# A change to a kernel

A Trainium2 kernel in raw Bass. Each change is traced through the code before it is run; then its result is given, and at the end why.

## The inputs

From the reference program:

~~~python
D_MODEL = 1024
BATCH = 1
SEQ = 256
DEPTH = 2
DEC_BATCH = 8
DEC_SEQ = 16
PAST_LEN = 256
CHUNK = 64
N_META = 16
HEAD_DIM = 64
N_HEADS_A = D_MODEL // (2 * HEAD_DIM)
N_HEADS_B = D_MODEL // (2 * HEAD_DIM)
N_KV_B = 2
GROUP_B = N_HEADS_B // N_KV_B
WINDOW = 128
WINDOW_CHUNKS = WINDOW // CHUNK
Q_BLOCK = 128
D_FF = 2816
N_EXPERTS = 8
TOP_K = 2
MOE_FF = 1408
EPS = 1e-6
NEG = -1e30
WIDTH_A = N_HEADS_A * HEAD_DIM
WIDTH_B = N_HEADS_B * HEAD_DIM
KV_WIDTH_B = N_KV_B * HEAD_DIM
OFF_QA = 0
OFF_KA = OFF_QA + WIDTH_A
OFF_VA = OFF_KA + WIDTH_A
OFF_FA = OFF_VA + WIDTH_A
OFF_QB = OFF_FA + N_HEADS_A
OFF_KB = OFF_QB + WIDTH_B
OFF_VB = OFF_KB + KV_WIDTH_B
IN_COLS = OFF_VB + KV_WIDTH_B
N_DENSE = (DEPTH + 1) // 2
N_MOE = DEPTH // 2
kernel_name = 'hybrid_fox_swa_stream_step'
_drawn_inputs = setup_inputs
def setup_inputs(seed: int = 0) -> dict:
    key = jax.random.key(seed)
    ks = jax.random.split(key, 28)
    f32 = jnp.float32
    def nrm(k, shape, scale=1.0):
        return jax.random.normal(k, shape, f32) * scale
    swa_rows = min(WINDOW, PAST_LEN)
    return {
        'x_prompt': nrm(ks[0], (BATCH, SEQ, D_MODEL)),
        'x_sample': nrm(ks[1], (DEC_BATCH, DEC_SEQ, D_MODEL)),
        'cache_fox_k': nrm(ks[2], (DEPTH, DEC_BATCH, PAST_LEN, N_HEADS_A, HEAD_DIM)),
        'cache_fox_v': nrm(ks[3], (DEPTH, DEC_BATCH, PAST_LEN, N_HEADS_A, HEAD_DIM)),
        'cache_fox_logf': jax.nn.log_sigmoid(2.0 + nrm(ks[4], (DEPTH, DEC_BATCH, PAST_LEN, N_HEADS_A))),
        'cache_swa_k': nrm(ks[5], (DEPTH, DEC_BATCH, swa_rows, N_KV_B, HEAD_DIM)),
        'cache_swa_v': nrm(ks[6], (DEPTH, DEC_BATCH, swa_rows, N_KV_B, HEAD_DIM)),
        'meta_tokens': nrm(ks[7], (N_META, D_MODEL)),
        'g_attn': 1.0 + nrm(ks[8], (DEPTH, D_MODEL), 0.05),
        'w_in': nrm(ks[9], (DEPTH, D_MODEL, IN_COLS), D_MODEL ** -0.5),
        'b_f': 2.0 + nrm(ks[10], (DEPTH, N_HEADS_A), 0.1),
        'qn_a': 1.0 + nrm(ks[11], (DEPTH, HEAD_DIM), 0.05),
        'kn_a': 1.0 + nrm(ks[12], (DEPTH, HEAD_DIM), 0.05),
        'qn_b': 1.0 + nrm(ks[13], (DEPTH, HEAD_DIM), 0.05),
        'kn_b': 1.0 + nrm(ks[14], (DEPTH, HEAD_DIM), 0.05),
        'sinks': nrm(ks[15], (DEPTH, N_HEADS_B)),
        'w_out': nrm(ks[16], (DEPTH, D_MODEL, D_MODEL), D_MODEL ** -0.5),
        'g_ffn': 1.0 + nrm(ks[17], (DEPTH, D_MODEL), 0.05),
        'w_gate': nrm(ks[18], (N_DENSE, D_MODEL, D_FF), D_MODEL ** -0.5),
        'w_up': nrm(ks[19], (N_DENSE, D_MODEL, D_FF), D_MODEL ** -0.5),
        'w_down': nrm(ks[20], (N_DENSE, D_FF, D_MODEL), D_FF ** -0.5),
        'w_router': nrm(ks[21], (N_MOE, D_MODEL, N_EXPERTS), D_MODEL ** -0.5),
        'b_router': nrm(ks[22], (N_MOE, N_EXPERTS), 0.01),
        'we_gate': nrm(ks[23], (N_MOE, N_EXPERTS, D_MODEL, MOE_FF), D_MODEL ** -0.5),
        'we_up': nrm(ks[24], (N_MOE, N_EXPERTS, D_MODEL, MOE_FF), D_MODEL ** -0.5),
        'we_down': nrm(ks[25], (N_MOE, N_EXPERTS, MOE_FF, D_MODEL), MOE_FF ** -0.5),
    }
def setup_inputs(seed=0):
    import zlib
    import numpy as np
    out = dict(_drawn_inputs(seed))
    spreads = {}
    factors = {'sinks': 2.748}
    for name, (base, spread) in spreads.items():
        noise = np.random.default_rng([zlib.crc32(name.encode()), seed]).standard_normal(out[name].shape)
        drawn = base * np.exp(spread * noise) if base else spread * noise
        out[name] = jnp.asarray(drawn.astype(out[name].dtype))
    for name, factor in factors.items():
        out[name] = (out[name] * factor).astype(out[name].dtype)
    return out
~~~

## The kernel

This version passes the check below. Parts that the changes do not touch are left out, as marked.

~~~python
from contextlib import ExitStack
import numpy as np
import concourse.bass as bass
from concourse import mybir
ALU = mybir.AluOpType
ACT = mybir.ActivationFunctionType
F32 = mybir.dt.float32
F32R = mybir.dt.float32r
U32 = mybir.dt.uint32
I32 = mybir.dt.int32
AX_X = mybir.AxisListType.X
P = 128
DEPTH = 2
# ... lines 14 to 16 left out
NMETA, SEQ = 16, 256
TP = NMETA + SEQ
BS, TSEQ = 8, 16
TSM = BS * TSEQ
T = TP + TSM
PAST = 256
CHUNK = 64
H = 8
NPAIR = 4
# ... lines 26 to 41 left out
QT = [(0, NMETA), (NMETA, 128), (NMETA + 128, 128), (TP, TSM)]
# ... lines 43 to 55 left out
DA, DB, DM, DS = 0, 144, 144 + 256, 144 + 256 + NMETA
NDIST = DS + 2 * 256
TRI = NMETA + 128
def shape_tables():
# ... lines 60 to 65 left out
    t = np.arange(TP)
    negtri = -1.0 * (p[:, None] <= np.arange(TRI + TP)[None, :] - TRI)
    b, q = p // TSEQ, p % TSEQ
# ... lines 69 to 74 left out
    def prompt_dist(rows, keys):
        ok = (chunk[keys][None] <= chunk[rows][:, None]) & (chunk[keys][None] >= chunk[rows][:, None] - 2)
        return np.where(ok, np.abs(rows[:, None] - keys[None]), BIG)
# ... lines 78 to 86 left out
    negslope = np.zeros((P, NPAIR, 4), f)
    for j in range(NPAIR):
# ... lines 89 to 93 left out
    bmask = (np.arange(TSM)[:, None] // TSEQ == np.arange(64)[None, :] // 2 % BS).astype(f)
# ... lines 95 to 114 left out
def unit_plan():
    units = []
    for l in range(DEPTH):
        for kind in ("swa", "fox"):
            for pr in range(NPAIR):
                for s in range(2):
                    units.append(dict(l=l, kind=kind, pr=pr, what="sample", h2=0, s=s, rows=128,
                                      keys=384 if kind == "fox" else 256, d0=DS + 256 * s))
                units[-1]["last_sample"] = True
                if l < DEPTH - 1:
                    units.append(dict(l=l, kind=kind, pr=pr, what="meta", h2=0, q0=0, k0=0, rows=64, keys=NMETA, d0=DM,
                                      tiles=[(0, 0, NMETA)]))
                for h2 in range(2):
                    units.append(dict(l=l, kind=kind, pr=pr, what="prompt", h2=h2, q0=16, k0=0, rows=128, keys=144, d0=DA,
                                      tiles=[(1, 16, P), (0, 0, NMETA)]))
                    if kind == "fox":
                        units.append(dict(l=l, kind=kind, pr=pr, what="prompt", h2=h2, q0=144, k0=0, rows=128, keys=TP,
                                          tiles=[(1, 16, P), (2, 144, P), (0, 0, NMETA)]))
                    else:
                        units.append(dict(l=l, kind=kind, pr=pr, what="prompt", h2=h2, q0=144, k0=16, rows=128, keys=256,
# ... lines 135 to 137 left out
    for n, u in enumerate(units):
        u["n"], u["g"], u["ki"] = n, g, of_kind[u["kind"]]
# ... lines 140 to 142 left out
UNITS = unit_plan()
BY_LAYER = [[u for u in UNITS if u["l"] == l] for l in range(DEPTH)]
NG = 2 * NPAIR
NCOL = NPAIR * 3 + 1
# ... lines 147 to 173 left out
def build(nc, xT, params, w_vf, w_col, w_o, w_gu, w_d, w_egu, w_ed0, w_ed1, w_r, ck_fox, cv_fox, clf,
          ck_swa, cv_swa, tables, o_kfox, o_vfox, o_lf, o_kswa, o_vswa, o_y):
    with ExitStack() as ctx:
        def sb(name, shape, dt=F32):
            return ctx.enter_context(nc.sbuf_tensor(name, shape, dt))
        def sem(name):
            return ctx.enter_context(nc.semaphore(name))
        bank = [ctx.enter_context(nc.psum_tensor(f"bank{i}", [P, 512], F32)) for i in range(8)]
        c_rows = nc.dram_tensor("c_rows", [TM, D], F32).ap()
        nf_rows = nc.dram_tensor("nf_rows", [DEPTH, H, TP], F32).ap()
# ... lines 184 to 204 left out
        nf_smp = sb("nf_smp", [P, 2, 384])
        eps_ms = nf_smp[:, :, :].rearrange("p s k -> p (s k)")[:, 0:T]
# ... lines 207 to 209 left out
        sq = sb("sq", [P, 2, T])
        rt = sb("rt", [P, 2, T])
        rs = sb("rs", [P, 2, T])
        sqsum = rt[:, 1, :]
# ... lines 214 to 221 left out
        (qk, qbd, v_tok, vb_tok, NFp, NFs, clf_sb, lbd, kc, vc, ksw, vsw, nf_pmt, osm) = ([None] * DEPTH for _ in range(14))
        for l in range(DEPTH):
# ... lines 224 to 228 left out
            NFp[l], _o = place(f"NFp{l}", _o, [P, TP])
# ... lines 230 to 232 left out
            kc[l], _o = place(f"kc{l}", _o, [P, 2048])
            vc[l], _o = place(f"vc{l}", _o, [P, 2048])
            ksw[l], _o = place(f"ksw{l}", _o, [P, 1024])
            vsw[l], _o = place(f"vsw{l}", _o, [P, 1024])
            nf_pmt[l], _o = place(f"nf_pmt{l}", _o, [P, 2 * TP])
# ... lines 238 to 266 left out
        gcol = sb("gcol", [P, 8])
        slot_of = sb("slot_of", [P, NT, E, 2], F32R)
        empty = sb("empty", [P, E])
        slot_tok = sb("slot_tok", [P, 2 * E], U32)
        gidx = sb("gidx", [P, 1], U32)
        didx = sb("didx", [P, 1], U32)
        cnt = sb("cnt", [1, 8])
        cnt_i = sb("cnt_i", [1, 2], I32)
        def table(name, *dims):
            o, n = TO[name]
            v = tab[:, o:o + n]
            if len(dims) == 2:
                v = v.rearrange("p (a b) -> p a b", a=dims[0])
            return v
        ident, pm, ones, mean = (table(x) for x in ("ident", "pm", "ones", "mean"))
        negtri = table("negtri")
        negones = negtri[:, TRI + P:TRI + 2 * P]
        newtri, cmask = table("newtri"), table("cmask")
        mmask = table("mmask")
        smask = table("smask", 2, P)
        dist = table("dist")
        negslope = table("negslope", NPAIR, 4)
        bmask, tris, iota = table("bmask"), table("tris"), table("iota")
        first, tokid, tok2 = table("first"), table("tokid"), table("tok2")
        raw_full = [sem(f"raw_full{i}") for i in range(RAW)]
        moe_full = [sem(f"moe_full{i}") for i in range(MRAW)]
        hi_ready, lo_ready, piece_done = sem("hi_ready"), sem("lo_ready"), sem("piece_done")
        aH_ready, aL_ready, yH_ready = sem("aH_ready"), sem("aL_ready"), sem("yH_ready")
        htmp_ready, hH_ready = sem("htmp_ready"), sem("hH_ready")
        xTH_ready, xTL_ready, mTH_ready, mTL_ready = (sem(x) for x in ("xTH_ready", "xTL_ready", "mTH_ready", "mTL_ready"))
        x_loaded = [sem(f"x_loaded{k}") for k in range(KD)]
        tab0_loaded, tab_loaded = sem("tab0_loaded"), sem("tab_loaded")
        em_ready, sqe_ready, us_ready, gs_ready = sem("em_ready"), sem("sqe_ready"), sem("us_ready"), sem("gs_ready")
        act_passed, dve_passed, pool_passed = sem("act_passed"), sem("dve_passed"), sem("pool_passed")
        tab2_loaded, eps_ready, lz_zeroed = sem("tab2_loaded"), sem("eps_ready"), sem("lz_zeroed")
        kc_loaded, vc_loaded, clf_loaded = sem("kc_loaded"), sem("vc_loaded"), sem("clf_loaded")
        va_copied, vb_copied, pe_in, pe_exp = sem("va_copied"), sem("vb_copied"), sem("pe_in"), sem("pe_exp")
        ctk_copied = sem("ctk_copied")
        par_loaded = sem("par_loaded")
        swc_loaded = sem("swc_loaded")
        gains_ready = sem("gains_ready")
        sq_ready, sq_used, mean_done = sem("sq_ready"), sem("sq_used"), sem("mean_done")
        root_ready, recip_ready, a_ready = sem("root_ready"), sem("recip_ready"), sem("a_ready")
        za_ready, ze_ready, zl_ready, logf_ready = (sem(x) for x in ("za_ready", "ze_ready", "zl_ready", "logf_ready"))
        lbd_ready, nf_done, nf_copied = sem("lbd_ready"), sem("nf_done"), sem("nf_copied")
        colroot_ready, colrecip_ready, col_done = sem("colroot_ready"), sem("colrecip_ready"), sem("col_done")
        qbd_zeroed, qbd_ready = sem("qbd_zeroed"), sem("qbd_ready")
        out_done = sem("out_done")
        scores_ready, biased, max_ready, negmax_ready = (sem(x) for x in (
            "scores_ready", "biased", "max_ready", "negmax_ready"))
        exp_ready, den_ready, recipd_ready, norm_ready = (sem(x) for x in (
            "exp_ready", "den_ready", "recipd_ready", "norm_ready"))
# ... lines 319 to 325 stand in the diff
        ctT_done, ctk_stored = sem("ctT_done"), sem("ctk_stored")
        logits_done, memv_ready, pos_done, route = sem("logits_done"), sem("memv_ready"), sem("pos_done"), sem("route")
        cnt_ready = sem("cnt_ready")
        oneh_ready, oneh_used, sidx_ready = sem("oneh_ready"), sem("oneh_used"), sem("sidx_ready")
        iota_ready, empty_ready = sem("iota_ready"), sem("empty_ready")
        gidx_ready, didx_ready, xg_loaded, xgT_done = (sem(x) for x in ("gidx_ready", "didx_ready", "xg_loaded", "xgT_done"))
        msilu_ready, mh_ready, mhT_done = sem("msilu_ready"), sem("mh_ready"), sem("mhT_done")
        my_copied, my_stored = ([sem(f"{x}{hf}") for hf in range(2)] for x in ("my_copied", "my_stored"))
        y12_loaded = [[sem(f"y12_loaded{hf}{x}") for x in range(NT)] for hf in range(2)]
        hT_done, y_half, y_ready, y_out = (sem(x) for x in ("hT_done", "y_half", "y_ready", "y_out"))
        SB = [4, 5, 6, 2]
        block = ctx.enter_context(nc.Block())
        last_of_g = {u["g"]: u["n"] for u in UNITS if u.get("last")}
        last_sample_of_g = {u["g"]: u["n"] for u in UNITS if u.get("last_sample")}
        def pair_tile(g):
            return (g + NPAIR) % NG
        after_sample = {u["n"]: u["g"] for u in UNITS if u.get("last_sample")}
        after_last = {u["n"]: u["g"] for u in UNITS if u.get("last")}
        def sink_col(u, t=None):
            x = 4 * u["pr"] + (2 if u["what"] == "meta" else 3 if u["what"] == "sample" else u["h2"])
            if t is None:
                return par[0:u["rows"], PC["sink"] + x:PC["sink"] + x + 1]
# ... lines 348 to 353 stand in the diff
        def landing(p):
            m = p - AT["moe"]
            if m >= 0 and m % MRAW >= RAW:
                return raw_more[:, m % MRAW - RAW, 0:WIDTH[p]]
            return raw[:, (AT["moe"] + m % MRAW if m >= 0 else p) % RAW, 0:WIDTH[p]]
        def split_high(p, it=None, per=0):
            w, m = WIDTH[p], p - AT["moe"]
            if m >= 0:
                nc.scalar.wait_ge(moe_full[m % MRAW], count(16 * (m // MRAW + 1), it, 16 * (per // MRAW)))
            else:
                nc.scalar.wait_ge(raw_full[p % RAW], count(16 * (p // RAW + 1), it, 16 * (per // RAW)))
            if p >= SPL:
                nc.scalar.wait_ge(piece_done, count(p - SPL + 1, it, per))
            nc.scalar.activation(WH[:, p % SPL, 0:w], landing(p), ACT.Copy).then_inc(hi_ready, 1)
        def split_low(p, it=None, per=0):
            w = WIDTH[p]
            nc.vector.wait_ge(hi_ready, count(p + 1, it, per))
            nc.vector.tensor_tensor(WL[:, p % SPL, 0:w], landing(p), WH[:, p % SPL, 0:w].bitcast(F32),
                                    ALU.subtract).then_inc(lo_ready, 1)
        def piece(p, n):
            return (WH[:, p % SPL, 0:WIDTH[p]].rearrange("p (a b) -> p a b", a=n),
                    WL[:, p % SPL, 0:WIDTH[p]].rearrange("p (a b) -> p a b", a=n))
        @block.sync
        def _(sp):
            def load(src, p, it=None, per=0):
                if p >= RAW:
                    sp.wait_ge(lo_ready, count(p - RAW + 1, it, per))
                sp.dma_start(raw[:, p % RAW, 0:WIDTH[p]], src).then_inc(raw_full[p % RAW], 16)
            def load_x(k):
                sp.dma_start(hT[:, k, :], xT[:, k, :]).then_inc(x_loaded[k], 16)
            load_x(0)
            load_x(1)
            for l in range(DEPTH):
                for i in range(4):
                    load(w_vf[l, i], AT["v", l] + i)
                    if l == 0 and i == 0:
                        for k in range(2, KD):
                            load_x(k)
                    if l == 0 and i == 1:
                        sp.dma_start(tab[:, 0:NTAB_NORM], tables[:, 0:NTAB_NORM]).then_inc(tab0_loaded, 16)
                    if l == 0 and i == 2:
                        sp.dma_start(tab[:, NTAB_NORM:NTAB_ATT], tables[:, NTAB_NORM:NTAB_ATT]).then_inc(tab_loaded, 16)
                if l:
                    sp.wait_ge(h_added2, KD * l)
                sp.dma_start(clf_sb[l][:, :, :].rearrange("p c n -> p (c n)"), clf[l]).then_inc(clf_loaded, 16)
                for x in range(NCOL):
                    load(w_col[l, x], AT["col", l] + x)
                    if x == 6:
                        sp.dma_start(ksw[l][:, :], ck_swa[l]).then_inc(swc_loaded, 16)
                        sp.dma_start(vsw[l][:, :], cv_swa[l]).then_inc(swc_loaded, 16)
                        sp.dma_start(kc[l][:, :], ck_fox[l, 0]).then_inc(kc_loaded, 16)
                        sp.dma_start(vc[l][:, :], cv_fox[l, 0]).then_inc(vc_loaded, 16)
                    if l == 0 and x == 4:
                        sp.dma_start(tab[:, NTAB_ATT:NTAB], tables[:, NTAB_ATT:NTAB]).then_inc(tab2_loaded, 16)
                        sp.dma_start(wr[:, :, :].rearrange("p k e -> p (k e)"), w_r[:, :]).then_inc(tab2_loaded, 16)
                for m in range(RAW):
                    load(w_o[l, m], AT["wo", l] + m)
                sp.wait_ge(nf_copied, 2 * l + 2)
# ... lines 412 to 432 stand in the diff
                    for x in range(2 * LOOP0):
                        load(w_gu[x], AT["gu"] + x)
                    with sp.Fori(0, (LOOP1 - LOOP0) // CBODY) as i:
                        for x in range(2 * LOOP0, 2 * LOOP0 + 2 * CBODY):
                            load(w_gu[bass.ds(i * (2 * CBODY) + x, 1)].rearrange("o p n -> (o p) n"), AT["gu"] + x,
                                 i, 2 * CBODY)
                    for x in range(2 * LOOP1, 2 * FCH):
                        load(w_gu[x], AT["gu"] + x)
                    for x in range(2 * KD):
                        load(w_d[x], AT["down"] + x)
            def load_moe(src, m, it=None):
                p = AT["moe"] + m
                if m >= MRAW:
                    sp.wait_ge(lo_ready, count(p - MRAW + 1, it, MPER))
                elif m >= RAW:
                    sp.wait_ge(piece_done, AT["moe"])
                else:
                    sp.wait_ge(lo_ready, p - RAW + 1)
                sp.dma_start(landing(p), src).then_inc(moe_full[m % MRAW], 16)
            def load_expert(e, x, n):
                if x % MPER < 16:
                    src = w_egu[bass.ds(e * 16 + x % MPER, 1)].rearrange("o p n -> (o p) n")
                else:
                    m, hf = DOWN[x - 16]
                    src = (w_ed1 if hf else w_ed0)[bass.ds(e * 4 + m, 1)].rearrange("o p n -> (o p) n")
                load_moe(src, x, n)
            for x in range(MPRE):
                load_moe(w_egu[x], x)
            for i, (t0, r) in enumerate(TT):
                sp.wait_ge(ctk_copied, 2 * i + 2)
                sp.dma_start(c_rows[P * i:P * i + P, :], ctk[0:r, i, :]).then_inc(ctk_stored, 16)
            sp.wait_ge(cnt_ready, 1)
            most = sp.value_load(cnt_i[0:1, 0:1], min_val=0, max_val=T)
            with sp.Fori(0, MAXR) as r:
                with sp.If(most > r * P):
                    with sp.Fori(0, E - 1) as e:
                        for x in range(MPRE, MPER):
                            load_expert(e, x, r * E + e)
                        for x in range(MPER, MPER + MPRE):
                            load_expert(e + 1, x, r * E + e)
                    for x in range(MPRE, MPER):
                        load_expert(E - 1, x, r * E + (E - 1))
                    with sp.If(most > r * P + P):
                        for x in range(MPER, MPER + MPRE):
                            load_expert(0, x, r * E + (E - 1))
                    with sp.Else():
                        for hf in range(2):
                            sp.wait_ge(my_stored[hf], (r * E + E) * 16)
                            for x in range(NT):
                                sp.dma_start(y12[hf][:, x, :], y_rows[hf][1 + 2 * P * x:1 + 2 * P * (x + 1), :].rearrange(
                                    "(t w) d -> t (w d)", w=2)).then_inc(y12_loaded[hf][x], 16)
        @block.gpsimd
        def _(pool):
            def sum_squares(l, w):
                i0 = l * SQ_PER_LAYER + (KD + NCOL) * w
                for k in range(1, KD):
                    pool.wait_ge(sq_ready, i0 + k + 1)
                    if k == 1:
                        nc.gpsimd.tensor_tensor(sqsum, sq[:, i0 % 2, :], sq[:, (i0 + 1) % 2, :], ALU.add).then_inc(sq_used, 2)
                    else:
                        pool.wait_ge(sq_used, i0 + k)
                        nc.gpsimd.tensor_tensor(sqsum, sqsum, sq[:, (i0 + k) % 2, :], ALU.add).then_inc(sq_used, 1)
            for l in range(DEPTH):
# ... lines 496 to 511 left out
                def add_eps(x):
# ... lines 513 to 515 left out
                    nc.gpsimd.tensor_tensor(sq[:, i % 2, :], sq[:, i % 2, :], eps_ms, ALU.add).then_inc(sqe_ready, 1)
                add_eps(0)
                add_eps(1)
                for x, c in enumerate(COLS):
# ... lines 520 to 525 left out
                    if c < 4 or c > 8:
                        dst = qbd[l][:, c if c < 4 else c - 5, :].rearrange("p (b h q) -> p b h q", b=BS, h=2)
                        for h2 in range(2):
                            last = nc.gpsimd.tensor_copy(
                                dst[64 * h2:64 * h2 + 64, :, h2, :],
                                qk[l][64 * h2:64 * h2 + 64, c, TP:T].rearrange("p (b q) -> p b q", b=BS))
# ... lines 532 to 537 left out
                for u in BY_LAYER[l]:
                    n, rows, keys = u["n"], u["rows"], u["keys"]
                    pool.wait_ge(recipd_ready, n + 1)
                    nc.gpsimd.tensor_scalar(prob[0:rows, n % 4, 0:keys], prob[0:rows, n % 4, 0:keys],
# ... lines 542 to 587 left out
        def _(pe):
# ... lines 589 to 615 left out
            def scores(u):
                n, l, pr, rows, keys = u["n"], u["l"], u["pr"], u["rows"], u["keys"]
                S = bank[SB[n % 4]]
                fox = u["kind"] == "fox"
                qc, kk = (pr, 4 + pr) if fox else (9 + pr, 8)
                if n >= 4:
                    pe.wait_ge(exp_ready, n - 3)
                if u["what"] == "prompt":
                    h0, q0, k0 = 64 * u["h2"], u["q0"], u["k0"]
                    last = mm(S[0:rows, 0:keys], qk[l][h0:h0 + 64, qc, q0:q0 + rows], qk[l][h0:h0 + 64, kk, k0:k0 + keys],
                              start=True, stop=True)
                elif u["what"] == "meta":
                    for h2 in range(2):
                        h0 = 64 * h2
                        last = mm(S[32 * h2:32 * h2 + 32, 0:keys], qk[l][h0:h0 + 64, qc, 0:32], qk[l][h0:h0 + 64, kk, 0:keys],
                                  start=True, stop=True)
                else:
                    s = u["s"]
                    past = PAST if fox else 128
                    d = pr if fox else 4 + pr
                    if fox:
                        pe.wait_ge(kc_loaded, 16 * (l * NPAIR + pr + 1))
# ... lines 638 to 640 left out
                    mm(S[:, past:past + P], qbd[l][:, d, 128 * s:128 * s + 128], qk[l][:, kk, TP:T], start=True, stop=True)
                    for b4 in range(4):
                        b = 4 * s + b4
                        keysT = kc[l][:, 256 * b:256 * b + 256] if fox else ksw[l][:, 128 * b:128 * b + 128]
                        last = mm(S[32 * b4:32 * b4 + 32, 0:past], qbd[l][:, d, 32 * b:32 * b + 32], keysT,
                                  start=True, stop=True, tile_position=(0, 32 * b4))
                last.then_inc(scores_ready, 1)
            def transposes(u):
                n, rows, keys = u["n"], u["rows"], u["keys"]
# ... lines 650 to 653 left out
                tiles = u["tiles"] if u["what"] != "sample" else [(None, c, P) for c in range(0, keys, P)]
# ... lines 655 to 658 left out
            def av(u):
                n, l, pr, rows, keys = u["n"], u["l"], u["pr"], u["rows"], u["keys"]
                fox = u["kind"] == "fox"
                pe.wait_ge(probT_copied, n + 1)
                if u["g"] and u["g"] != UNITS[n - 1]["g"]:
                    pe.wait_ge(s_copied, u["g"])
                if u["g"] and UNITS[n - 1].get("last_sample"):
# ... lines 666 to 668 left out
                c0 = 128 * pr if fox else 0
                if u["what"] != "sample":
                    for h2 in ((0, 1) if u["what"] == "meta" else (u["h2"],)):
                        h0, cols, x0 = 64 * h2, rows, 0
                        if u["what"] == "meta":
                            cols, x0 = NMETA, 32 * h2
# ... lines 675 to 678 left out
                else:
                    s = u["s"]
                    nk = 3 if fox else 2
                    if fox:
                        pe.wait_ge(vc_loaded, 16 * (l * NPAIR + pr + 1))
                    mm(bank[1][:, 128 * s:128 * s + 128], pT[:, P * (nk - 1):P * nk], values[:, 3, c0:c0 + 128],
                       start=True, stop=False)
                    for i in range(nk - 1):
                        for b4 in range(4):
                            b = 4 * s + b4
                            vals = vc[l][:, (2 * b + i) * 128:(2 * b + i) * 128 + 128] if fox else vsw[l][:, 128 * b:128 * b + 128]
# ... lines 690 to 692 left out
                last.then_inc(av_done, 1)
# ... lines 694 to 698 left out
            for l in range(DEPTH):
# ... lines 700 to 722 left out
                def head_mean(x):
# ... lines 724 to 729 left out
                    mm(bank[4 + x % 2][:, 0:T], pm, sq[:, i % 2, :], start=True, stop=True).then_inc(sq_used, 1)
# ... lines 731 to 744 left out
                for i, (t0, r) in enumerate(QT[:3]):
                    last = mm(bank[6][0:H, 0:TP], lf[0:r, i, :], negtri[0:r, TRI - t0:TRI - t0 + TP], start=(i == 0), stop=(i == 2))
# ... lines 747 to 769 left out
                pe.wait_ge(y_copied, (l + 1) * NG)
                pe.wait_ge(s_copied, (l + 1) * NG)
# ... lines 772 to 918 left out
        def _(act):
            A = nc.scalar.activation
            def square(i, src):
                if i >= 2:
                    act.wait_ge(sq_used, i - 1)
                A(sq[:, i % 2, :], src, ACT.Square).then_inc(sq_ready, 1)
# ... lines 925 to 941 left out
            for l in range(DEPTH):
# ... lines 943 to 957 left out
                def head_root(x):
# ... lines 959 to 961 left out
                    A(rt[:, x % 2, :], bank[4 + x % 2][:, 0:T], ACT.Sqrt).then_inc(colroot_ready, 1)
# ... lines 963 to 969 left out
                def exps(u):
                    n, rows, keys = u["n"], u["rows"], u["keys"]
# ... lines 972 to 977 left out
                    A(prob[0:rows, n % 4, 0:keys], bank[SB[n % 4]][0:rows, 0:keys], ACT.Exp, bias=nm,
                      accum_out=small[0:rows, 8 + n % 4:9 + n % 4]).then_inc(exp_ready, 1)
                def copy_T(u):
                    n, rows, keys = u["n"], u["rows"], u["keys"]
                    act.wait_ge(probT_done, n + 1)
                    if n >= 3:
                        act.wait_ge(av_done, n - 2)
                    PT = bank[7 if n % 2 else 3]
                    nk = (keys - NMETA if keys % P else keys) // P
# ... lines 987 to 989 left out
                    if keys % P:
                        w = keys % P
                        last = A(probT[0:w, n % 3, nk * P:nk * P + rows], PT[0:w, nk * P:nk * P + rows], ACT.Copy)
                    last.then_inc(probT_copied, 1)
                def copy_samples(g):
                    act.wait_ge(av_done, last_sample_of_g[g] + 1)
                    A(osm[l][:, :], bank[1][:, 0:256], ACT.Copy).then_inc(osm_copied, 1)
                def take_samples(g):
                    act.wait_ge(osT_done, g + 1)
                    smp = bank[1][:, 256:512].rearrange("p (b h q) -> p b h q", b=BS, h=2)
                    for h2 in range(2):
                        last = A(aH[l][64 * h2:64 * h2 + 64, pair_tile(g), TP:T].rearrange("p (b q) -> p b q", b=BS),
                                 smp[64 * h2:64 * h2 + 64, :, h2, :], ACT.Copy)
                    last.then_inc(sH_ready, 1)
                def take_prompt(g):
                    act.wait_ge(av_done, last_of_g[g] + 1)
                    t0 = 0 if l < DEPTH - 1 else NMETA
                    A(aH[l][:, pair_tile(g), t0:TP], bank[0][:, t0:TP], ACT.Copy).then_inc(yH_ready, 1)
# ... lines 1008 to 1026 left out
                if l % 2 == 0:
                    act.wait_ge(mean_done, 3)
                    A(rt[:, 0, :], bank[6][:, 0:T], ACT.Sqrt, bias=eps_col[:, 0:1]).then_inc(root_ready, 1)
                    def chunk(c, it=None):
# ... lines 1031 to 1033 left out
                        A(sq[:, c % 2, :], sq[:, c % 2, :], ACT.Silu).then_inc(silu_ready, 1)
# ... lines 1035 to 1114 left out
        def _(dve):
# ... lines 1116 to 1130 left out
            for l in range(DEPTH):
                for x, nm in enumerate(("qn_a", "qn_b")):
                    V.tensor_scalar(gq[:, x:x + 1], par[:, PC[nm]:PC[nm] + 1], HD ** -0.5, None, ALU.mult)
                V.tensor_scalar(nsink[:, :], par[:, PC["sink"]:PC["sink"] + 16], -1.0, None, ALU.mult).then_inc(gains_ready, 1)
                dve.wait_ge(gains_ready, l + 1)
                v = AT["v", l]
                for i in range(3):
                    split_low(v + i + SPL)
                if l == 0:
                    dve.wait_ge(lz_zeroed, 2)
                dve.wait_ge(root_ready, 2 * l + 1)
                V.reciprocal(rsc[:, :, :], rtc[:, :, :]).then_inc(recip_ready, 1)
                dve.wait_ge(recip_ready, 2 * l + 1)
                dve.wait_ge(piece_done, v + 4)
                bf = par[:, PC["b_f"]:PC["b_f"] + H]
                for i, (t0, r) in enumerate(QT):
                    rest = H * HD - VHALF
                    by = rsc[0:r, i, 0:1]
                    V.scalar_tensor_tensor(lz[0:r, i, :], bank[4 + i][0:r, rest + P:VHALF], by, bf[0:r, :], ALU.mult, ALU.add)
                    V.tensor_scalar(v_tok[l][0:r, i, VHALF:], bank[4 + i][0:r, 0:rest], by, None, ALU.mult)
                    V.tensor_scalar(vb_tok[l][0:r, i, :], bank[4 + i][0:r, rest:rest + P], by, None, ALU.mult).then_inc(vb_copied, 1)
                split_low(v + 3 + SPL)
                dve.wait_ge(vb_copied, 4 * (l + 1))
                V.scalar_tensor_tensor(le[:, :, :], lz[:, :, :], -1.0, lz[:, :, :], ALU.mult, ALU.max).then_inc(za_ready, 1)
                dve.wait_ge(zl_ready, l + 1)
                V.scalar_tensor_tensor(lf[:, :, :], lz[:, :, :], 0.0, le[:, :, :], ALU.min, ALU.subtract).then_inc(logf_ready, 1)
                dve.wait_ge(logf_ready, l + 1)
                V.tensor_tensor(lbd[l][:, :].rearrange("p (j b h) -> p j b h", j=NPAIR, b=BS),
                                bmask.rearrange("p (j b h) -> p j b h", j=NPAIR, b=BS),
                                lf[:, 3, :].rearrange("p (j h) -> p j h", j=NPAIR).unsqueeze(2).to_broadcast([P, NPAIR, BS, 2]),
                                ALU.mult).then_inc(lbd_ready, 1)
                for x in range(-1, NCOL):
                    if x + 1 < NCOL:
                        split_low(AT["col", l] + x + 1 + SPL)
                    if x < 0:
                        dve.wait_ge(mean_done, 2 if l == 0 else 5)
                        V.tensor_scalar(eps_ms, bank[6][:, 0:T], EPS, EPS * EPS, ALU.mult, ALU.add).then_inc(em_ready, 1)
                        continue
                    c = COLS[x]
                    i = l * NCOL + x
                    dve.wait_ge(colroot_ready, i + 1)
                    V.reciprocal(rs[:, x % 2, :], rt[:, x % 2, :]).then_inc(colrecip_ready, 1)
                    dve.wait_ge(colrecip_ready, i + 1)
                    g = (gq[:, 0:1] if c < 4 else par[:, PC["kn_a"]:PC["kn_a"] + 1] if c < 8 else
                         par[:, PC["kn_b"]:PC["kn_b"] + 1] if c == 8 else gq[:, 1:2])
                    V.scalar_tensor_tensor(qk[l][:, c, :], bank[x % 4][:, 0:T], g, rs[:, x % 2, :],
                                           ALU.mult, ALU.mult).then_inc(col_done, 1)
                dve.wait_ge(nf_done, 2 * l + 1)
                V.tensor_copy(NFp[l][0:H, :], bank[6][0:H, 0:TP]).then_inc(nf_copied, 1)
                dve.wait_ge(nf_done, 2 * l + 2)
                V.tensor_copy(NFs[l][0:64, :], bank[7][0:64, 0:384]).then_inc(nf_copied, 1)
                if l == 0:
                    dve.wait_ge(tab2_loaded, 32)
                def add_bias(u):
                    n, rows, keys = u["n"], u["rows"], u["keys"]
# ... lines 1186 to 1203 stand in the diff
                        V.scalar_tensor_tensor(S[0:rows, 0:keys], dist[0:rows, u["d0"]:u["d0"] + keys],
                                               negslope[0:rows, u["pr"], col:col + 1], S[0:rows, 0:keys],
                                               ALU.mult, ALU.add).then_inc(biased, 1)
                def add_mask(u):
                    n, rows, keys = u["n"], u["rows"], u["keys"]
                    S = bank[SB[n % 4]]
                    dve.wait_ge(nf_added, u["ki"] + 1)
                    w = min(keys, P)
                    m = dict(prompt=cmask, meta=mmask[0:rows, :], sample=smask[:, u.get("s", 0), :])[u["what"]]
                    V.tensor_tensor(S[0:rows, keys - w:keys], S[0:rows, keys - w:keys], m, ALU.add).then_inc(biased, 1)
                def row_max(u):
                    n, rows, keys = u["n"], u["rows"], u["keys"]
                    S = bank[SB[n % 4]]
                    dve.wait_ge(biased, n + 1)
                    if u["kind"] == "fox":
                        V.tensor_reduce(small[0:rows, 4 + n % 4:5 + n % 4], S[0:rows, 0:keys], AX_X, ALU.max,
                                        negate=True).then_inc(negmax_ready, 1)
                    else:
                        V.tensor_reduce(small[0:rows, n % 4:n % 4 + 1], S[0:rows, 0:keys], AX_X, ALU.max,
                                        negate=True).then_inc(max_ready, 1)
                def max_with_sink(u):
                    n, rows = u["n"], u["rows"]
                    dve.wait_ge(max_ready, u["ki"] + 1)
                    V.tensor_tensor(small[0:rows, 4 + n % 4:5 + n % 4], small[0:rows, n % 4:n % 4 + 1],
                                    nsink_col(u), ALU.min).then_inc(negmax_ready, 1)
                def add_sink(u):
                    n, rows = u["n"], u["rows"]
                    dve.wait_ge(exp_ready, n + 1)
                    V.tensor_tensor(small[0:rows, 20 + n % 4:21 + n % 4], small[0:rows, 8 + n % 4:9 + n % 4],
                                    small[0:rows, 16 + n % 4:17 + n % 4], ALU.add).then_inc(den_ready, 1)
                def reciprocal(u):
                    n, rows = u["n"], u["rows"]
                    x = 8 if u["kind"] == "fox" else 20
                    if u["kind"] == "fox":
                        dve.wait_ge(exp_ready, n + 1)
                    else:
                        dve.wait_ge(den_ready, u["ki"] + 1)
                    V.reciprocal(small[0:rows, 12 + n % 4:13 + n % 4], small[0:rows, x + n % 4:x + n % 4 + 1]
                                 ).then_inc(recipd_ready, 1)
                def take_samples(g):
                    dve.wait_ge(sH_ready, g + 1)
                    smp = bank[1][:, 256:512].rearrange("p (b h q) -> p b h q", b=BS, h=2)
                    for h2 in range(2):
                        hs = slice(64 * h2, 64 * h2 + 64)
                        last = V.tensor_tensor(aL[l][hs, pair_tile(g), TP:T].rearrange("p (b q) -> p b q", b=BS), smp[hs, :, h2, :],
                                               aH[l][hs, pair_tile(g), TP:T].bitcast(F32).rearrange("p (b q) -> p b q", b=BS),
                                               ALU.subtract)
                    last.then_inc(s_copied, 1)
                def take_prompt(g):
                    dve.wait_ge(yH_ready, g + 1)
                    t0 = 0 if l < DEPTH - 1 else NMETA
                    V.tensor_tensor(aL[l][:, pair_tile(g), t0:TP], bank[0][:, t0:TP], aH[l][:, pair_tile(g), t0:TP].bitcast(F32),
# ... lines 1256 to 1279 left out
                for m in range(KD):
# ... lines 1281 to 1283 left out
                    V.tensor_tensor(hT[:, m, t0:T], hT[:, m, t0:T], bank[m % 2][:, t0:T], ALU.add).then_inc(h_added, 1)
# ... lines 1285 to 1292 left out
                if l % 2 == 0:
# ... lines 1294 to 1296 left out
                    V.reciprocal(rs[:, 0, :], rt[:, 0, :]).then_inc(recip_ready, 1)
                    dve.wait_ge(recip_ready, 2 * l + 2)
                    def chunk(c, it=None):
# ... lines 1300 to 1302 left out
                        V.tensor_tensor(sq[:, c % 2, :], bank[2 * (c % 2)][:, 0:T], rs[:, 0, :], ALU.mult).then_inc(gs_ready, 1)
                        dve.wait_ge(piece_done, count(p + 2, it, 2 * CBODY))
                        up = rt[:, c % 2, :]
# ... lines 1306 to 1314 left out
                        V.tensor_tensor(high, sq[:, c % 2, :], up, ALU.mult).then_inc(hH_ready, 1)
                        V.tensor_tensor(up, sq[:, c % 2, :], up, ALU.mult).then_inc(htmp_ready, 1)
                        dve.wait_ge(hH_ready, count(c + 1, it, CBODY))
                        dve.wait_ge(htmp_ready, count(c + 1, it, CBODY))
                        V.tensor_tensor(low, rt[:, c % 2, :], high.bitcast(F32), ALU.subtract).then_inc(hid_ready, 1)
# ... lines 1320 to 1326 left out
                    for m in range(KD):
                        split_low(AT["down"] + 2 * m + SPL)
                        dve.wait_ge(piece_done, AT["down"] + 2 * m + 2)
                        V.tensor_tensor(hT[:, m, :], hT[:, m, :], bank[4 + m % 4][:, 0:T], ALU.add).then_inc(h_added2, 1)
# ... lines 1331 to 1342 left out
            def b4(ap, shape):
                return ap.to_broadcast(shape)
# ... lines 1345 to 1349 left out
            for i in range(NT):
                V.scalar_tensor_tensor(lg[:, i, :], bank[3 + i][:, 0:E], rsc[:, i, 0:1], br, ALU.mult, ALU.add).then_inc(route, 1)
            steps[0] = NT
            dve.wait_ge(route, NT)
            lge = lg[:, :, :].unsqueeze(3).to_broadcast([P, NT, E, E])
            lgo = lg[:, :, :].unsqueeze(2).to_broadcast([P, NT, E, E])
# ... lines 1356 to 1359 left out
            step(V.tensor_tensor(cmp2[:, :, :], cmp2[:, :, :], first.unsqueeze(1).to_broadcast([P, NT, 64]), ALU.mult))
            step(V.tensor_tensor(cmp1[:, :, :], cmp1[:, :, :], cmp2[:, :, :], ALU.add))
            step(V.tensor_reduce(rank[:, :, :], c1, AX_X, ALU.add))
            V.tensor_scalar(mem[:, :, :], rank[:, :, :], 1.5, None, ALU.is_lt).then_inc(memv_ready, 1)
            dve.wait_ge(memv_ready, 1)
            step(V.tensor_scalar(posm[:, :, :], mem[:, :, :], -1e6, 1e6, ALU.mult, ALU.add))
            step(V.tensor_scalar(tmp8[:, :, :], rank[:, :, :], 0.5, None, ALU.is_gt))
            step(V.tensor_tensor(slot_of[:, :, :, 1], tmp8[:, :, :], tok2.unsqueeze(2).to_broadcast([P, NT, E]), ALU.add))
            step(V.tensor_copy(slot_of[:, :, :, 0], tokid.unsqueeze(2).to_broadcast([P, NT, E])))
            dve.wait_ge(pos_done, 1)
            pos = bank[2][:, 64:64 + NT * E].rearrange("p (t e) -> p t e", t=NT)
            step(V.tensor_tensor(posm[:, :, :], posm[:, :, :], pos, ALU.add))
# ... lines 1372 to 1375 left out
            def find_slots(n, nth, after_first=None):
                def hot(e):
                    if e >= 2:
                        dve.wait_ge(oneh_used, n + (e - 1))
                    V.tensor_tensor(onehot[:, e % 2, :].rearrange("p (t s) -> p t s", t=NT),
                                    iota.unsqueeze(1).to_broadcast([P, NT, P]),
                                    posm[:, :, e:e + 1].to_broadcast([P, NT, P]), ALU.is_equal).then_inc(oneh_ready, 1)
# ... lines 1383 to 1391 left out
                V.tensor_scalar(posm[:, :, :], posm[:, :, :], -float(P), None, ALU.add).then_inc(iota_ready, 1)
# ... lines 1393 to 1399 left out
                V.tensor_tensor(slot_tok[:, E:E + 1], empty[:, 0:1], bank[5][:, 1:2], ALU.add)
                V.tensor_tensor(slot_tok[:, E + 1:2 * E], empty[:, 1:E], found[:, :, 1], ALU.add).then_inc(sidx_ready, 1)
# ... lines 1402 to 1405 left out
            V.tensor_tensor(tmp8[:, :, :], lg[:, :, :], rden[:, 0:NT].unsqueeze(2).to_broadcast([P, NT, E]),
# ... lines 1407 to 1409 left out
            step(V.tensor_reduce(rden[:, 0:NT], gate[:, :, :], AX_X, ALU.add))
            step(V.reciprocal(rden[:, 4:4 + NT], rden[:, 0:NT]))
            step(V.tensor_tensor(gate[:, :, :], gate[:, :, :], rden[:, 4:4 + NT].unsqueeze(2).to_broadcast([P, NT, E]), ALU.mult))
            for w, sel in enumerate((sel1, sel2)):
                step(V.tensor_tensor(tmp8[:, :, :], gate[:, :, :], sel[:, :, :], ALU.mult))
                step(V.tensor_reduce(gcol[:, NT * w:NT * w + NT], tmp8[:, :, :], AX_X, ALU.add))
# ... lines 1416 to 1469 left out
            for hf in range(2):
                for x in range(NT):
# ... lines 1472 to 1474 left out
                    V.scalar_tensor_tensor(out, y[:, x, 0:512], gcol[:, x:x + 1], bank[YB[x][hf]][:, :],
                                           ALU.mult, ALU.add).then_inc(y_half, 1)
                    dve.wait_ge(y_half, NT * hf + x + 1)
                    V.scalar_tensor_tensor(out, y[:, x, 512:1024], gcol[:, NT + x:NT + x + 1], out,
                                           ALU.mult, ALU.add).then_inc(y_ready, 1)
def kernel(**inputs):
# ... lines 1481 to 1491 left out
    for l in range(DEPTH):
# ... lines 1493 to 1496 left out
        pair_cols = [np.r_[HD * j:HD * j + HD, HD * (4 + j):HD * (4 + j) + HD] for j in range(NPAIR)]
# ... lines 1498 to 1500 left out
        rows = np.concatenate([np.arange(A)] + [A + pc for pc in pair_cols])
        w_o = x["w_out"][l][rows]
        wo.append(np.stack([tiles(w_o[:, P * m:P * m + P]) for m in range(KD)]))
        sk = np.zeros((P, NPAIR, 4), sinks.dtype)
        for j in range(NPAIR):
# ... lines 1506 to 1520 left out
    ck = c(kf.reshape(DEPTH, BS, PAST, NPAIR, P).transpose(0, 3, 4, 1, 2)).reshape(DEPTH, NPAIR, P, -1)
    cv = c(vf_c.reshape(DEPTH, BS, 2, P, NPAIR, P).transpose(0, 4, 3, 1, 2, 5)).reshape(DEPTH, NPAIR, P, -1)
    cl = c(x["cache_fox_logf"].reshape(DEPTH, BS, 2, P, NPAIR, 2).transpose(0, 3, 2, 4, 1, 5)).reshape(DEPTH, P, -1)
    cks = c(x["cache_swa_k"].reshape(DEPTH, BS, P, P).transpose(0, 3, 1, 2)).reshape(DEPTH, P, -1)
    cvs = c(x["cache_swa_v"].reshape(DEPTH, BS, P, P).transpose(0, 2, 1, 3)).reshape(DEPTH, P, -1)
    arrays = {
# ... lines 1527 to 1529 left out
        "ck_fox": ck, "cv_fox": cv, "clf": cl, "ck_swa": cks, "cv_swa": cvs, "tables": _TABLES,
# ... lines 1531 to 1536 left out
    outs = {"o_kfox": (DEPTH, NPAIR, P, T), "o_vfox": (DEPTH, T, A), "o_lf": (DEPTH, T, H), "o_kswa": (DEPTH, P, T),
# ... lines 1538 to 1549 left out
    def prompt(a):
        return c(a[:, None, :TP])
    def sample(a):
        return c(a[:, TP:].reshape((DEPTH, BS, TSEQ) + a.shape[2:]))
    return (c(y[:SEQ][None]), c(y[SEQ:].reshape(BS, TSEQ, D)), prompt(kf), prompt(vf_o), prompt(lf),
            c(ks[:, None, TP - W:TP]), c(vs[:, None, TP - W:TP]), sample(kf), sample(vf_o), sample(lf),
            sample(ks), sample(vs))
~~~

## The check

Each version is built for the chip and then run in the instruction-level simulator with its race detector on. The run must end, and the outputs must be finite and agree with the reference within bounds. A version can fail by a data race, a semaphore race, a deadlock, NaN or inf, wrong values, a read of memory that it has not written, or a refusal by the build. The simulator fills memory that was never written with NaN and refuses most reads of bytes that still belong to an earlier tile.

## Change 1, to the kernel above

~~~diff
--- before.py
+++ after.py
@@ -319,7 +319,8 @@
         probT_done, probT_copied, av_done, y_copied = (sem(x) for x in (
             "probT_done", "probT_copied", "av_done", "y_copied"))
         h_added = sem("h_added")
-        nf_stored, nfs_loaded, nfp_loaded, nf_added = (sem(x) for x in ("nf_stored", "nfs_loaded", "nfp_loaded", "nf_added"))
+        nf_stored, nf_added = sem("nf_stored"), sem("nf_added")
+        nfs_loaded, nfp_loaded = ([sem(f"{x}{y}") for y in range(2)] for x in ("nfs_loaded", "nfp_loaded"))
         osm_copied, osT_done, sH_ready, s_copied = (sem(x) for x in ("osm_copied", "osT_done", "sH_ready", "s_copied"))
         silu_ready, hid_ready = sem("silu_ready"), sem("hid_ready")
         h_added2 = sem("h_added2")
@@ -348,6 +349,11 @@
             return t[0:u["rows"], x:x + 1]
         def nsink_col(u):
             return sink_col(u, nsink)
+        def nf_of(l, pr):
+            if pr % 2 == 0:
+                return nf_smp, nf_pmt[l][:, :]
+            return (sq[:, :, :].rearrange("p s t -> p (s t)")[:, 0:768].rearrange("p (s k) -> p s k", s=2),
+                    rt[:, :, :].rearrange("p s t -> p (s t)")[:, 0:2 * TP])
         groups = [[0, 1], [2, 3, 4], [5, 6, 7], [8, 9, 10]]
         def count(c, it, per):
             return c if it is None else it * per + c
@@ -412,21 +418,24 @@
                 sp.dma_start(nf_rows[l], NFp[l][0:H, :]).then_inc(nf_stored, 16)
                 sp.dma_start(nf_seqs[l], NFs[l][0:64, :]).then_inc(nf_stored, 16)
                 sp.wait_ge(nf_stored, 32 * (l + 1))
-                for pr in range(NPAIR):
-                    prev = last_sample_of_g[l * NG + NPAIR + pr - 1]
-                    if pr:
-                        sp.wait_ge(scores_ready, prev + 1)
-                        sp.dma_start(kc[l][:, :], ck_fox[l, pr]).then_inc(kc_loaded, 16)
-                        sp.wait_ge(nf_added, UNITS[prev]["ki"] + 1)
+                def load_nf(pr):
+                    smp, pmt = nf_of(l, pr)
                     for s in range(2):
                         rows = nf_seqs[l, 16 * pr + 8 * s:16 * pr + 8 * s + 8, :]
-                        sp.dma_start(nf_smp[:, s, :], rows.unsqueeze(1).to_broadcast([8, TSEQ, 384])).then_inc(nfs_loaded, 16)
-                    if pr:
-                        sp.wait_ge(av_done, prev + 1)
-                        sp.dma_start(vc[l][:, :], cv_fox[l, pr]).then_inc(vc_loaded, 16)
-                        sp.wait_ge(nf_added, UNITS[last_of_g[l * NG + NPAIR + pr - 1]]["ki"] + 1)
-                    sp.dma_start(nf_pmt[l][:, :], nf_rows[l, 2 * pr:2 * pr + 2, :].rearrange("(o h) t -> o (h t)", o=1)
-                                 .to_broadcast([P, 2 * TP])).then_inc(nfp_loaded, 16)
+                        sp.dma_start(smp[:, s, :], rows.unsqueeze(1).to_broadcast([8, TSEQ, 384])).then_inc(nfs_loaded[pr % 2], 16)
+                    sp.dma_start(pmt, nf_rows[l, 2 * pr:2 * pr + 2, :].rearrange("(o h) t -> o (h t)", o=1)
+                                 .to_broadcast([P, 2 * TP])).then_inc(nfp_loaded[pr % 2], 16)
+                load_nf(0)
+                load_nf(1)
+                for pr in range(1, NPAIR):
+                    before = l * NG + NPAIR + pr - 1
+                    sp.wait_ge(scores_ready, last_sample_of_g[before] + 1)
+                    sp.dma_start(kc[l][:, :], ck_fox[l, pr]).then_inc(kc_loaded, 16)
+                    sp.wait_ge(av_done, last_sample_of_g[before] + 1)
+                    sp.dma_start(vc[l][:, :], cv_fox[l, pr]).then_inc(vc_loaded, 16)
+                    if pr + 1 < NPAIR:
+                        sp.wait_ge(nf_added, UNITS[last_of_g[before]]["ki"] + 1)
+                        load_nf(pr + 1)
                 for m in range(RAW, KD):
                     load(w_o[l, m], AT["wo", l] + m)
                 if l % 2 == 0:
@@ -1186,18 +1195,19 @@
                     S = bank[SB[n % 4]]
                     dve.wait_ge(scores_ready, n + 1)
                     if u["kind"] == "fox":
+                        smp, pmt = nf_of(u["l"], u["pr"])
                         if u["what"] == "meta":
-                            dve.wait_ge(nfp_loaded, 16 * (u["l"] * NPAIR + u["pr"] + 1))
-                            V.tensor_tensor(S[0:32, 0:keys], S[0:32, 0:keys], nf_pmt[l][0:32, 0:keys], ALU.add)
-                            V.tensor_tensor(S[32:64, 0:keys], S[32:64, 0:keys], nf_pmt[l][32:64, TP:TP + keys], ALU.add
+                            dve.wait_ge(nfp_loaded[u["pr"] % 2], 16 * (u["l"] * 2 + u["pr"] // 2 + 1))
+                            V.tensor_tensor(S[0:32, 0:keys], S[0:32, 0:keys], pmt[0:32, 0:keys], ALU.add)
+                            V.tensor_tensor(S[32:64, 0:keys], S[32:64, 0:keys], pmt[32:64, TP:TP + keys], ALU.add
                                             ).then_inc(nf_added, 1)
                             return
                         if u["what"] == "prompt":
-                            dve.wait_ge(nfp_loaded, 16 * (u["l"] * NPAIR + u["pr"] + 1))
-                            nf = nf_pmt[l][0:rows, u["h2"] * TP:u["h2"] * TP + keys]
+                            dve.wait_ge(nfp_loaded[u["pr"] % 2], 16 * (u["l"] * 2 + u["pr"] // 2 + 1))
+                            nf = pmt[0:rows, u["h2"] * TP:u["h2"] * TP + keys]
                         else:
-                            dve.wait_ge(nfs_loaded, 32 * (u["l"] * NPAIR + u["pr"] + 1))
-                            nf = nf_smp[:, u["s"], :]
+                            dve.wait_ge(nfs_loaded[u["pr"] % 2], 32 * (u["l"] * 2 + u["pr"] // 2 + 1))
+                            nf = smp[:, u["s"], :]
                         V.tensor_tensor(S[0:rows, 0:keys], S[0:rows, 0:keys], nf, ALU.add).then_inc(nf_added, 1)
                     else:
                         col = 2 if u["what"] == "meta" else 3 if u["what"] == "sample" else u["h2"]
~~~

### Trace

1. The hunks in order.
 - Semaphores: `nfs_loaded` and `nfp_loaded` become lists of two; `nf_added` and `nf_stored` stay single.
 - `nf_of(l, pr)`: even `pr` gives `nf_smp` and `nf_pmt[l]`; odd `pr` gives views of `sq` (768 columns) and `rt` (544 columns).
 - SP queue: `load_nf(0)` and `load_nf(1)` come first, then for `pr` 1 to 3 `kc` and `vc`, and, if `pr + 1 < NPAIR`, `load_nf(pr + 1)`. The old wait on `nf_added` of the last sample is removed.
 - `add_bias`: reads the views from `nf_of` and waits on the parity semaphore with a new threshold.

2. Shapes. TP = 16 + 256 = 272, TSM = 128, T = 400. `sq` and `rt` are [P, 2, 400], so 800 fp32 per partition once flattened. `[:, 0:768]` split into 2 × 384 fits in 800, and 2·TP = 544 fits in 800. `smp[:, s, :]` is [128, 384], the shape that `nf_smp[:, s, :]` has. `pmt` is [128, 544], the shape of `nf_pmt[l][:, :]`. The sample unit has 384 keys. The furthest prompt slice is `u["h2"] * TP:u["h2"] * TP + keys` with h2 = 1 and keys = 272, ending at 544. The meta slice `TP:TP + keys` ends at 288. Both views have dtype F32, as do `nf_rows` and `nf_seqs` as far as `nf_rows` is printed, so the loads do no new cast. No SBUF is added.

3. Operand rules. Each changed add has one PSUM input, S, and one SBUF input. The PSUM page of the Trainium skill allows a VectorE instruction at most one tensor input from PSUM, and `sq` and `rt` come from `sb(...)`. The meta halves start at partitions 0 and 32 on both inputs, as before. The DMA destinations are SBUF views that step partitions only in dim 0 and run contiguously along the row. The operands are legal.

4. Semaphore supply. Two names are added: `nfs_loaded0/1` and `nfp_loaded0/1` replace two single ones. The printed list comes to roughly 130, RAW and MRAW entries included, against the 256 on the core, of which some are reserved. Nothing else printed bears these names.

5. Could another engine still be using `sq` when `load_nf(1)` writes it? The last column of layer l is x = 12. Its chain: ACT squares into `sq`, Pool's `add_eps` adds `eps_ms` in place, PE's `head_mean` reads it into `bank[4 + x % 2]`, ACT's root goes from that bank to `rt` and increments `colroot_ready`. DVE then runs `dve.wait_ge(colroot_ready, i + 1)`. The bank value depends on the matmul having finished reading `sq`. DVE follows with `nf_copied`, and SP has `sp.wait_ge(nf_copied, 2 * l + 2)` before the stores to DRAM. So the last column's `sq` users are behind the SP wait; the preceding column's slot went through the same chain. The ACT wait inside `head_root` stands in lines left out, but it belongs to a version that passes and is needed for its read of the bank. Closed by the `nf_copied` wait.

6. The same for `rt`. Its last column reader is `V.reciprocal(rs[:, x % 2, :], rt[:, x % 2, :]).then_inc(colrecip_ready, 1)`, and DVE waits `colrecip_ready, i + 1` for each x, the last included, before the `qk` multiply. That is completion, not merely queue order, and it precedes `nf_copied`. `sqsum = rt[:, 1, :]` is read by the mean matmul of the first norm; `dve.wait_ge(mean_done, 2 if l == 0 else 5)` stands before the columns. Closed.

7. Does anything write `sq` or `rt` while attention is still reading them? After the columns the printed writers are the FFN norm squares, Pool's `sum_squares` into `sqsum`, the root into `rt[:, 0, :]` and the chunks. The FFN squares take the new hT, which comes from `h_added`; the output projection sits behind PE's `y_copied, (l + 1) * NG` and `s_copied, (l + 1) * NG`. Those counts need every fox group through its scores, exp and AV, so every `nf_added` has been passed through `add_mask`'s `dve.wait_ge(nf_added, u["ki"] + 1)` and the row maximum. Pool's sum needs `sq_ready` from those squares. Apart from the loads of `load_nf`, the attention-time writers in print include `prob`, `probT`, `small`, `osm`, `aH` and `aL`, none of them named on `sq` or `rt`. Allocations in lines 214 to 221 are left out, so an alias there cannot be checked.

8. Could a late DMA write land in `sq` or `rt` after the FFN starts? Pair 3's sample waits on `nfs_loaded[1]` and its prompts wait on `nfp_loaded[1]`, each at the full count, and DVE passes both before the last group's results. All three DMAs of `load_nf(3)` have landed. Closed.

9. Counts. Layer 0, parity 0: pr 0 gives nfs 32 and nfp 16, pr 2 gives 64 and 32. Thresholds: 32·(0 + 0 + 1) = 32 and 32·(0 + 1 + 1) = 64; nfp 16 and 32. Parity 1 with pr 1 and 3 gives the same. Layer 1: pr 0 asks 32·3 = 96 and pr 3 asks 32·(2 + 1 + 1) = 128, when four loads of that parity have added 128; nfp asks 48 to 64. All agree.

10. Could increments of two loads mix in one semaphore? The Trainium skill's DMA page warns that partial increments of a later DMA can meet a wait meant for an earlier one. At loop trip pr = 1, `load_nf(2)` follows `sp.wait_ge(nf_added, UNITS[last_of_g[before]]["ki"] + 1)` with `before` = pair 0. The last unit of that group is a prompt, whose DVE add ran after nfs 32 and nfp 16 were full. Trip pr = 2 puts `load_nf(3)` behind pair 1 likewise. Layer 1's loads follow all of layer 0. The two DMAs of one load share nfs, but the wait asks for the sum of both. No mixing; with one semaphore and two loads in flight there would have been.

11. Buffer reuse. The removed wait on the last sample's `nf_added` guarded `nf_smp`. The last unit of the same group has a larger `ki` and DVE increments in program order, so its wait covers the sample's read as well as every prompt read. `load_nf(2)` overwrites `nf_smp` and `nf_pmt[l]` after pair 0, and `load_nf(3)` overwrites `sq` and `rt` after pair 1. Closed by that same line.

12. `eps_ms` occupies the head of `nf_smp`. In layer 1 DVE writes it before the columns, and `load_nf(0)` comes after `nf_copied` reaches 4; Pool's reads are upstream of the column chain of step 5. In the other direction, layer 0's last readers of `nf_smp` are pair 2's samples, far before. Unaffected.

13. Deadlock? SP trip pr = 1 waits scores and AV of pair 0's samples, whose nf was loaded by `load_nf(0)`. It then waits for pair 0's last prompt. Pair 1 runs on `load_nf(1)` and the kc and vc just issued. Trip 2 waits pair 1's samples, then pair 1's last prompt; pair 2's nf came at trip 1. Trip 3 waits pair 2's samples and issues only kc and vc; pair 3's nf came at trip 2. Every wait points at an earlier pair. The kc and vc thresholds 16·(l·4 + pr + 1) still match, pair 0 being loaded at x == 6. The remaining `w_o` loads follow. No cycle.

14. Are the bytes written before read? `nf_rows[l]` and `nf_seqs[l]` are stored before `nf_stored, 32 * (l + 1)`, and both early loads follow it. The values for odd pairs use the same rows `16 * pr + 8 * s` and `2 * pr`.

15. Weighing. No fault was found in the printed lines. The riskiest new access is the DMA of `load_nf(1)` into `sq` and `rt`, scratch of the column norm; `sp.wait_ge(nf_copied, 2 * l + 2)`, behind the last `colrecip_ready` wait, closes it on the early side and the `y_copied` and `s_copied` waits on the late side. What remains is an unseen user of `sq` or `rt` in the omitted lines. The forecast is a pass.

Verdict before the run: it passes the check (chance of passing: 88 in 100).

### Result

The version passed the check.

## Why change 1 passed

A near version failed with a semaphore race:

~~~text
SemaphoreRace: DVE (I-9009) waits for semaphore $188 nfs_loaded >= 32, which can be met by SP (I-162) (incremented it to 16), SP (I-163) (incremented it to 32) and also by SP (I-165) (incremented it to 48), SP (I-166) (incremented it to 64): on hardware the wait may pass after either.
~~~

From that version to this one (the hunks that bear on the fault; one other is left out):

~~~diff
--- before.py
+++ after.py
@@ -320,5 +320,6 @@
             "probT_done", "probT_copied", "av_done", "y_copied"))
         h_added = sem("h_added")
-        nf_stored, nfs_loaded, nfp_loaded, nf_added = (sem(x) for x in ("nf_stored", "nfs_loaded", "nfp_loaded", "nf_added"))
+        nf_stored, nf_added = sem("nf_stored"), sem("nf_added")
+        nfs_loaded, nfp_loaded = ([sem(f"{x}{y}") for y in range(2)] for x in ("nfs_loaded", "nfp_loaded"))
         osm_copied, osT_done, sH_ready, s_copied = (sem(x) for x in ("osm_copied", "osT_done", "sH_ready", "s_copied"))
         silu_ready, hid_ready = sem("silu_ready"), sem("hid_ready")
@@ -422,7 +423,7 @@
                     for s in range(2):
                         rows = nf_seqs[l, 16 * pr + 8 * s:16 * pr + 8 * s + 8, :]
-                        sp.dma_start(smp[:, s, :], rows.unsqueeze(1).to_broadcast([8, TSEQ, 384])).then_inc(nfs_loaded, 16)
+                        sp.dma_start(smp[:, s, :], rows.unsqueeze(1).to_broadcast([8, TSEQ, 384])).then_inc(nfs_loaded[pr % 2], 16)
                     sp.dma_start(pmt, nf_rows[l, 2 * pr:2 * pr + 2, :].rearrange("(o h) t -> o (h t)", o=1)
-                                 .to_broadcast([P, 2 * TP])).then_inc(nfp_loaded, 16)
+                                 .to_broadcast([P, 2 * TP])).then_inc(nfp_loaded[pr % 2], 16)
                 load_nf(0)
                 load_nf(1)
@@ -1203,8 +1204,8 @@
                             return
                         if u["what"] == "prompt":
-                            dve.wait_ge(nfp_loaded, 16 * (u["l"] * NPAIR + u["pr"] + 1))
+                            dve.wait_ge(nfp_loaded[u["pr"] % 2], 16 * (u["l"] * 2 + u["pr"] // 2 + 1))
                             nf = pmt[0:rows, u["h2"] * TP:u["h2"] * TP + keys]
                         else:
-                            dve.wait_ge(nfs_loaded, 32 * (u["l"] * NPAIR + u["pr"] + 1))
+                            dve.wait_ge(nfs_loaded[u["pr"] % 2], 32 * (u["l"] * 2 + u["pr"] // 2 + 1))
                             nf = smp[:, u["s"], :]
                         V.tensor_tensor(S[0:rows, 0:keys], S[0:rows, 0:keys], nf, ALU.add).then_inc(nf_added, 1)
~~~

The place most likely to break is having two loads in flight. `load_nf(0)` and `load_nf(1)` are issued with no wait between them. The near version counted both on one `nfs_loaded`. Its message has DVE I-9009 waiting for 32, while I-162 and I-163 raise the count to 16 and 32, and I-165 and I-166 to 48 and 64. These are likely the four DMAs of pairs 0 and 1; the message gives ids, not pairs.

The rule is in the message (a wait that different increments can meet) and on the skill's DMA page: an increment arrives as parts from engines that finish independently, so a later DMA's parts can fill an earlier one's count. Here `nfs_loaded[pr % 2]` and the threshold `32 * (u["l"] * 2 + u["pr"] // 2 + 1)` give each buffer its own count. Within a layer, the next load of the same parity, `load_nf(pr + 1)`, stands behind `sp.wait_ge(nf_added, UNITS[last_of_g[before]]["ki"] + 1)`, which DVE reaches only after the earlier threshold was met.

That wait also guards reuse of the buffers. `sp.wait_ge(nf_copied, 2 * l + 2)` keeps `load_nf(1)` off `sq` and `rt` until the column norms finish. In the kernel before the change, the waits on `nf_added` between pairs kept the single semaphore safe.

The trace in hindsight. The forecast was right. Step 10 decided it: it says that with one semaphore and two loads in flight there would have been mixing, which is what the near version's run reported for `nfs_loaded`. Steps 5 to 8 and 11 close the buffer hazards. Recounted, step 9's layer 1 thresholds hold: 96 for pair 0 and 128 for pair 3, against four loads of 32.

Steps 5 and 7 rested partly on left-out lines, the ACT wait in `head_root` and any alias in the allocations. The pass settles those doubts for the simulator only; a chip run is not run.

To carry over. When a change lets two DMA loads be in flight where waits once kept them apart, check that each in-flight buffer counts on its own semaphore, or that the wait asks for the sum of both, and that the next load into it waits for a consumer that already met the earlier threshold.
